# A change to a kernel

A Trainium2 kernel in Tile. Each change is traced through the code before it is run; then its result is given, and at the end why.

## The inputs

From the reference program:

~~~python
D_MODEL = 1024
BATCH = 1
SEQ = 1024
DEPTH = 2
GRID_W = 64
CTX_LEN = 256
HEAD_DIM = 64
ROPE_THETA = 10000.0
NORM_EPS = 1e-6
NEG_INF = -1e30
GLA_HEADS = 4
GLA_DK = 32
GLA_DV = 64
GLA_RANK = 16
GLA_NORMALIZER = 16.0
GLA_CHUNK = 64
GLA_W = GLA_HEADS * GLA_DV
SWA_HEADS = 8
SWA_KV_HEADS = 2
SWA_GROUP = SWA_HEADS // SWA_KV_HEADS
SWA_WINDOW = 128
SWA_BLOCK = 128
SWA_W = SWA_HEADS * HEAD_DIM
RWKV_HEADS = 4
RWKV_N = 64
RWKV_W = RWKV_HEADS * RWKV_N
RWKV_W_RANK = 64
RWKV_A_RANK = 64
RWKV_G_RANK = 128
RWKV_GN_EPS = 64e-5
MIX_W = GLA_W + SWA_W + RWKV_W
D_FF = -(-8 * D_MODEL // (3 * 256)) * 256
GLA_SIZES = (GLA_HEADS * GLA_DK, GLA_HEADS * GLA_DK, GLA_W, GLA_W, GLA_RANK, GLA_RANK)
SWA_SIZES = (SWA_W, SWA_KV_HEADS * HEAD_DIM, SWA_KV_HEADS * HEAD_DIM)
RWKV_SIZES = (RWKV_W, RWKV_W, RWKV_W, RWKV_W_RANK, RWKV_W_RANK, RWKV_A_RANK, RWKV_A_RANK, RWKV_G_RANK)
GLA_COLS = sum(GLA_SIZES)
SWA_COLS = sum(SWA_SIZES)
RWKV_COLS = sum(RWKV_SIZES)
def setup_inputs(seed: int = 0) -> dict:
    key = jax.random.key(seed)
    ks = iter(jax.random.split(key, 40))
    nrm = lambda shape, scale: scale * jax.random.normal(next(ks), shape, jnp.float32)
    L, D = DEPTH, D_MODEL
    shift_base = jnp.array([0.25, 0.5, 0.25], jnp.float32)[None, :, None]
    return {
        'x': nrm((BATCH, SEQ, D), 1.0),
        'c': nrm((BATCH, D), 1.0),
        'ctx': nrm((BATCH, CTX_LEN, D), 1.0),
        'c_ctx': nrm((D,), 1.0),
        'ada_w': nrm((L, D, 6 * D), 0.5 * D ** -0.5),
        'ada_b': nrm((L, 6 * D), 0.02),
        'norm_mix_g': 1.0 + nrm((L, D), 0.05),
        'norm_ffn_g': 1.0 + nrm((L, D), 0.05),
        'w_in': nrm((L, D, IN_COLS), D ** -0.5),
        'w_out': nrm((L, MIX_W, D), MIX_W ** -0.5),
        'gla_decay_w': nrm((L, 2, GLA_RANK, GLA_HEADS * GLA_DK), GLA_RANK ** -0.5),
        'gla_decay_b': nrm((L, 2, GLA_HEADS * GLA_DK), 0.1),
        'gla_norm_g': 1.0 + nrm((L, GLA_DV), 0.05),
        'swa_sink': nrm((L, SWA_HEADS), 0.5),
        'rwkv_shift_w': shift_base + nrm((L, 3, RWKV_COLS), 0.05),
        'rwkv_w0': -1.0 + nrm((L, 2, RWKV_W), 0.5),
        'rwkv_w2': nrm((L, 2, RWKV_W_RANK, RWKV_W), RWKV_W_RANK ** -0.5),
        'rwkv_a0': nrm((L, 2, RWKV_W), 0.1),
        'rwkv_a2': nrm((L, 2, RWKV_A_RANK, RWKV_W), RWKV_A_RANK ** -0.5),
        'rwkv_g2': nrm((L, RWKV_G_RANK, RWKV_W), RWKV_G_RANK ** -0.5),
        'rwkv_k_k': 0.85 + nrm((L, RWKV_W), 0.05),
        'rwkv_k_a': 1.0 + nrm((L, RWKV_W), 0.05),
        'rwkv_r_k': nrm((L, RWKV_HEADS, RWKV_N), 0.1),
        'rwkv_ln_g': 1.0 + nrm((L, RWKV_W), 0.05),
        'rwkv_ln_b': nrm((L, RWKV_W), 0.02),
        'ffn_w_gate': nrm((L, D, D_FF), D ** -0.5),
        'ffn_w_up': nrm((L, D, D_FF), D ** -0.5),
        'ffn_w_down': nrm((L, D_FF, D), D_FF ** -0.5),
        'final_norm_g': 1.0 + nrm((D,), 0.05),
    }
def setup_inputs(seed=0):
    import zlib
    import numpy as np
    out = dict(_drawn_inputs(seed))
    spreads = {}
    factors = {'norm_mix_g': 3.116,
     'gla_decay_b': 8.0,
     'gla_norm_g': 8.0,
     'swa_sink': 64.0,
     'rwkv_w2': 2.917,
     'rwkv_a0': 8.0,
     'rwkv_k_k': 53.413,
     'rwkv_k_a': 5.455,
     'rwkv_ln_g': 8.0,
     'rwkv_ln_b': 45.977,
     'norm_ffn_g': 6.187}
    for name, (base, spread) in spreads.items():
        noise = np.random.default_rng([zlib.crc32(name.encode()), seed]).standard_normal(out[name].shape)
        drawn = base * np.exp(spread * noise) if base else spread * noise
        out[name] = __import__('jax').numpy.asarray(drawn.astype(out[name].dtype))
    for name, factor in factors.items():
        out[name] = (out[name] * factor).astype(out[name].dtype)
    return out
~~~

## The kernel

This version passes the check below. Parts that the changes do not touch are left out, as marked.

~~~python
import math
from contextlib import ExitStack, nullcontext
import numpy as np
import concourse.bass as bass
import concourse.tile as tile
from concourse import mybir
from concourse._compat import with_exitstack
F32 = mybir.dt.float32
F32R = mybir.dt.float32r
U8 = mybir.dt.uint8
I32 = mybir.dt.int32
BF16 = mybir.dt.bfloat16
# ... lines 13 to 27 left out
P = 128
D = 1024
KD = 8
SEQ = 1024
CTX = 256
T = SEQ + CTX
# ... lines 34 to 39 left out
NC = T // 64
# ... lines 41 to 77 left out
def _constants():
# ... lines 79 to 81 left out
    scan = np.ones((128, 512), f)
    scan[:, ::64] = 0.0
# ... lines 84 to 90 left out
    lev = np.zeros((5, 128, 2, 4, 32), f)
    for l in range(1, 6):
        m = (s // 2 ** l == t // 2 ** l) * (s // 2 ** (l - 1) != t // 2 ** (l - 1))
        lev[l - 1, :, 0] = (m * (s < t))[:, None, :]
        lev[l - 1, :, 1] = (m * (s > t))[:, None, :]
    lev = np.ascontiguousarray(lev.transpose(1, 0, 2, 3, 4)).reshape(128, 5 * 256)
    eye32 = np.concatenate([np.eye(32, dtype=f)] * 4, 0)
# ... lines 98 to 102 left out
    cst = np.concatenate([eye, bd, scan, mgr.reshape(128, -1), eye32, swam.reshape(128, -1),
                          lev], 1)
# ... lines 105 to 109 left out
    rope = np.stack([np.cos(ang), np.sin(ang) * sign], 1).astype(f)
# ... lines 111 to 113 left out
for _n, _w in [("eye", 128), ("bd", 128), ("scan", 512), ("mgr", 256), ("eye32", 32),
               ("swam", 256), ("lev", 1280)]:
# ... lines 116 to 119 left out
def block_kernel(ctx: ExitStack, tc: tile.TileContext, a):
    nc = tc.nc
    V, S, G, SY = nc.vector, nc.scalar, nc.gpsimd, nc.sync
    class Tensor:
        t = 0.0
        def matmul(self, out, lhsT, rhs, **kw):
            n, k, m = math.prod(rhs.shape[1:]), lhsT.shape[0], math.prod(lhsT.shape[1:])
            if rhs.dtype == F32:
                self.t += n * 1.06 if k <= 32 else max(130.0 if m <= 64 else 215.0, n * 1.67)
            else:
                self.t += n / 2.4
            return nc.tensor.matmul(out, lhsT, rhs, **kw)
        def transpose(self, *args):
            self.t += 108.0
            return nc.tensor.transpose(*args)
    TE = Tensor()
    def pool_of(name, bufs=1, side="left", space=None):
# ... lines 137 to 152 left out
    eye, ones, bd = C("eye"), C("scan")[:, 1:2], C("bd")
# ... lines 154 to 163 left out
    Dall = [keep.tile([P, 4, NC], F32, name=f"Dall{l}") for l in range(DEPTH)]
# ... lines 165 to 169 left out
    SY.dma_start(cin, a["cc"])
    cs = keep.tile([P, KD, 2], F32, name="cs")
    S.activation(cs.rearrange("p k s -> p s k"), cin, AF.Silu)
    def wide(pool):
        c32 = pool.tile([P, KD, 32], F32, name="c32")
        G.memset(c32, 0.0)
        G.tensor_copy(c32[:, :, 0:2], cs)
# ... lines 177 to 180 left out
    def ada(l, r, pool, pp, tag, bufs, spool, pbufs=1, c32=None):
        ps = pp.tile([P, 512], F32, name="ps_ada", tag=tag, bufs=pbufs)
        for j in range(8) if c32 is None else ():
            acc = pool.tile([P, 2, 256], F32, name="acc_ada", bufs=1)
            for k in range(KD):
# ... lines 186 to 189 left out
                for s in range(2):
                    if k == 0:
                        S.mul(acc[:, s], w[:, 0], cs[:, k, s:s + 1])
                    else:
                        p = spool.tile([P, 512], F32, name="p_ada", tag="tmp", bufs=5)[:, 0:256]
                        S.mul(p, w[:, k % 2], cs[:, k, s:s + 1])
                        G.tensor_tensor(acc[:, s], acc[:, s], p, ALU.add)
# ... lines 197 to 215 left out
        for cb in range(4):
# ... lines 217 to 220 left out
            V.tensor_tensor(dst, src, b.unsqueeze(1).to_broadcast([P, 2, 4]), ALU.add)
        for w_, (sc, nm, rr) in enumerate(((8, "nmix", 0), (32, "nffn", 2))):
            if rr == r:
                g = par[:, l, PC[nm]:PC[nm] + KD]
                V.scalar_tensor_tensor(Am[:, l, w_], mods[:, l, :, sc:sc + KD], 1.0,
                                       g.unsqueeze(1).to_broadcast([P, 2, KD]), ALU.add, ALU.mult)
        yield
    class Norm:
        def __init__(self, x, pool, pp, tag, bufs=1, own=None, apart=False, direct=None):
            self.x, self.pool, self.pp, self.tag, self.bufs, self.own = x, pool, pp, tag, bufs, own or pool
            self.acc, self.apart, self.direct = {}, apart, direct
        def add(self, o, g0, n):
# ... lines 233 to 242 left out
            else:
                S.activation(sq[:, :n], self.x[:, o, g0:g0 + n], AF.Square)
                (G if 0 < o < 5 else V).tensor_tensor(self.acc[g0], self.acc[g0], sq[:, :n], ALU.add)
# ... lines 246 to 251 left out
        def rstd(self, g0, n):
# ... lines 253 to 260 left out
            rb = self.bank("ps_rb")
            for i in range(m):
                TE.matmul(rb[:, i * P:(i + 1) * P], r[:, i:i + 1].to_broadcast([P, P]), eye)
            return rb
        def modulated(self, l, w_, g0, n, h):
            rb = self.rstd(g0, n)
            s = 1 if g0 < CTX else 0
            for k in range(KD):
                t = self.pool.tile([P, 512], F32, name="nt", tag="tmp", bufs=5)
                B = mods[:, l, s, w_ * 24 + k:w_ * 24 + k + 1]
                V.scalar_tensor_tensor(t[:, :n], self.x[:, k, g0:g0 + n], Am[:, l, w_, s, k:k + 1], rb[:, :n],
                                       ALU.mult, ALU.mult)
                S.activation(h[:, k, 0, :n], t[:, :n], AF.Identity, bias=B)
                if k in MG[l, w_]:
                    S.activation(t[:, :n], t[:, :n], AF.Identity, bias=B)
                    G.tensor_tensor(h[:, k, 1, :n], t[:, :n], h[:, k, 0, :n].bitcast(F32), ALU.subtract)
# ... lines 277 to 280 left out
    def split(dst, src):
        S.copy(dst[:, 0], src)
        V.tensor_tensor(dst[:, 1], src, dst[:, 0].bitcast(F32), ALU.subtract)
    def weight(pool, src, bufs=3, raws=2, cut=0):
        raw = pool.tile([P, KD, P], F32, name="w_raw", bufs=raws)
        SY.dma_start(raw, src)
        hl = pool.tile([P, 2, KD, P], F32R, name="w_hl", bufs=bufs)
        for ks in (slice(0, cut), slice(cut, KD)) if cut else (slice(0, KD),):
# ... lines 289 to 310 left out
    d_ab = dram.tile([P, 4, NC, 4, 64], F32, name="d_ab")
# ... lines 312 to 316 left out
    d_gD = dram.tile([P, 2, NC], F32, name="d_gD")
# ... lines 318 to 323 left out
    def in_rwkv(l, h, wpool, pool, bpool, cpool, pp, beside, first):
# ... lines 325 to 328 left out
        H = [slice(0, 64), slice(64, 128)]
# ... lines 330 to 340 left out
        def conv(*names):
            hls, rws = [], []
            for nm in names:
                hls.append(first if nm == COLS[0] and first else weight(wpool, a["w_in"][l, COLS.index(nm)], 2, 1))
                rw = cpool.tile([P, T + 3], F32, name="rw", bufs=2)
                for z in (257, T + 2) if nm in lat_only else (0, 257, T + 2):
                    G.memset(rw[:, z:z + 1], 0.0)
                rws.append(rw)
            for g0, n in GROUPS if first is None else GROUPS[::-1]:
                for nm, hl, rw in zip(names, hls, rws):
# ... lines 351 to 356 left out
                    S.copy(rw[:, g0 + o:g0 + o + n], ps[:, :n])
# ... lines 358 to 369 left out
        def scan_inputs(j, o, t0, n, d):
# ... lines 371 to 377 left out
            for w_, (dst, nm, src) in enumerate(((z, "w0", "lw"), (ta, "a0", "la"))):
# ... lines 379 to 383 left out
            if d == 0:
                V.tensor_tensor_scan(bc[:, :n], C("scan")[:, :n], z[:, :n], 0.0, ALU.mult, ALU.add)
            else:
                V.tensor_tensor_scan(bc[:, :n][:, ::-1], C("scan")[:, :n], z[:, :n][:, ::-1], 0.0, ALU.mult, ALU.add)
            Ep = bpool.tile([P, 8, 65], F32, name="Ep", bufs=1)[:, :m]
            G.memset(Ep[:, :, 0:1] if d == 0 else Ep[:, :, 64:65], 1.0)
# ... lines 390 to 394 left out
            V.tensor_copy(Dall[l][:, u, c0:c0 + m].unsqueeze(2), Ep[:, :, 64:65] if d == 0 else Ep[:, :, 0:1])
            W = bpool.tile([P, 8, 4, 64], F32, name="W", bufs=2)[:, :m]
            G.tensor_tensor(W[:, :, 0, :], kk, ex, ALU.mult)
            if lat_only and t0 < CTX:
                G.memset(W[:, :, 1, :], 0.0)
# ... lines 400 to 405 left out
            G.tensor_tensor(W[:, :, 2, :], c3(z), k_, ALU.mult)
            SY.dma_start(d_ab[:, u, c0:c0 + m], W)
        conv(*COLS[:2])
        for nm in COLS[:9]:
# ... lines 410 to 414 left out
            elif nm == "lg":
# ... lines 416 to 418 left out
                for j in range(2):
                    for o, t0, n in out_pieces:
# ... lines 421 to 423 left out
                        S.copy(gt[:, :n], ps[:, :n])
# ... lines 425 to 458 left out
    def tokens_of(aux, tmp, y, t0, n, dst):
# ... lines 460 to 463 left out
        S.copy(vt[:, :n], pt[:, :n])
        SY.dma_start(dst[:, t0 // P:(t0 + n) // P, :], vt[:, :n].rearrange("p (i c) -> p i c", c=P))
    def in_rest(l, h, cols, wpool, pool, own, ypool, pp, spawn):
# ... lines 467 to 470 left out
        def drain(nm, g0, n, ps):
            y = ypool.tile([P, 512], F32, name="in", bufs=2) if nm in ("gl", "gq", "gk") else tmp("in")
            scale = {"gq": 32.0 ** -0.5, "sq": 0.125}.get(nm[:2])
            if scale is None:
                S.copy(y[:, :n], ps[:, :n])
# ... lines 476 to 493 left out
            else:
                if g0 >= CTX:
                    r0 = g0 - CTX
                    rp = ypool.tile([P, 2, 512], F32, name="rope", bufs=1)
# ... lines 498 to 502 left out
                    G.tensor_tensor(y, y, rp[:, 0, :], ALU.mult)
                    V.tensor_tensor(y, y, t1, ALU.add)
                hl_ = [pool.tile([P, 512], F32R, name="qk_hl", tag="tmp", bufs=5) for _ in range(2)]
                S.copy(hl_[0][:, :n], y[:, :n])
# ... lines 507 to 510 left out
        def in_gla_all():
            dw = own.tile([P, 2, P], F32, name="dw")
            SY.dma_start(dw, a["lora"][l, :, 1280:1536].rearrange("p (d n) -> p d n", d=2))
            for t0 in range(0, T, 256):
                yield from in_gla(l, t0, pool, own, pp, dw)
        for nm in cols:
            hl = weight(wpool, a["w_in"][l, COLS.index(nm)], 2, 1)
            for g0, n in GROUPS:
# ... lines 519 to 521 left out
                for k in range(KD):
                    for i, (wp, hp) in enumerate(PASSES):
# ... lines 524 to 529 left out
    def in_gla(l, t0, pool, own, pp, dw):
        n = 256
        tmp = lambda name: own.tile([P, n], F32, name="gl_" + name)
        gi = own.tile([P, 3, n], F32, name="gi")
# ... lines 534 to 537 left out
        for d in range(2):
# ... lines 539 to 546 left out
            sc = C("scan")[:, :n]
# ... lines 548 to 556 left out
            V.tensor_copy(dD.unsqueeze(2), c3(e)[:, :, end:end + 1])
            SY.dma_start(d_gD[:, d, t0 // 64:(t0 + n) // 64], dD)
            G.tensor_tensor(u, u, gi[:, 2, :], ALU.mult)
# ... lines 560 to 563 left out
            G.tensor_tensor(c3(z), c3(u), dD.unsqueeze(2).to_broadcast([P, n // 64, 64]), ALU.mult)
# ... lines 565 to 567 left out
    def known(at, keys):
        def when():
            ts = [at.get(k) for k in keys if k[1] >= 0]
            return None if None in ts else max(ts, default=0)
        return when
    class Weave:
# ... lines 574 to 576 left out
        def spawn(self, gen, rank=0, lead=0):
            self.jobs.append([rank, TE.t + lead, None, gen])
# ... lines 579 to 608 left out
    def column(mh, t):
        g0 = max(g for g in mh if g <= t * P)
        return mh[g0], slice(t * P - g0, t * P - g0 + P)
    def mixers(ctx_, l, t_first, ins, h, wpool, dpool):
# ... lines 613 to 616 left out
        with pool_of("dr") as ypool, pool_of("fin") as fpool, tc.tile_pool(name="mxp", bufs=1, space=PSUM, reuse_waits="tile") as pp:
            with pool_of("rw", side="right") as rpool, pool_of("gi", side="right") as ipool:
                scanned = rwkv_mixer(l, t_first, rpool, fpool, pp, w.spawn)
                def dense():
                    yield from in_rest(l, h, COLS[9:NCOL - HOLD], wpool, dpool, ipool, ypool, sgp[0], w.spawn)
                    yield scanned
                    yield from in_rest(l, h, COLS[NCOL - HOLD:], wpool, dpool, None, ypool, sgp[0], w.spawn)
# ... lines 624 to 632 left out
    HS = [(slice(h_ * 32, h_ * 32 + 32), slice(h_ * 64, h_ * 64 + 64)) for h_ in range(4)]
    def gla_states(d, t, kt, vt, St, gD, ps_of, into, n=2):
        out = []
        for i, c in enumerate(((0, 1) if d == 0 else (1, 0))[:n]):
            ps = ps_of("ps_gu")[:, 0:64]
            cs = slice(c * 64, c * 64 + 64)
            for hs, vs in HS:
                TE.matmul(ps[hs], kt[cs, hs], vt[cs, vs])
            new = into(i)
            V.scalar_tensor_tensor(new, St, gD[:, d, 2 * t + c:2 * t + c + 1], ps, ALU.mult, ALU.add)
            out.append(new)
            St = new
        return out
    def gla_backward(pool, keep_, ps_of, spawn):
        gD = keep_.tile([P, 2, NC], F32, name="gD")
# ... lines 648 to 650 left out
        def load(t):
            kt = pool.tile([P, P], F32, name="b_kt", bufs=2)
            SY.dma_start(kt, d_gk[:, t, 1])
            vt = pool.tile([P, 256], F32, name="b_vt", bufs=2)
            SY.dma_start(vt, d_gv[:, t])
            return kt, vt
        def gen():
            ahead = load(SIG[0])
            yield GB
            for i, t in enumerate(SIG):
                kt, vt = ahead
                if i + 1 < NT:
                    ahead = load(SIG[i + 1])
# ... lines 664 to 666 left out
        spawn(gen(), 8)
        return gD, Sb
    def gla_mixer(l, t_first, mh, back, pool, late, pp, spawn):
# ... lines 670 to 673 left out
        V.tensor_reduce(own, eye.rearrange("p (h j) -> p h j", h=4), AX.X, ALU.add)
        at = {}
        after = lambda *keys: known(at, keys)
        data = [{} for _ in range(NT)]
        def load(t, nm):
            shape, src = {"kt": ([P, P], d_gk[:, t, 0]), "vt": ([P, 256], d_gv[:, t]),
                          "qk": ([P, 4, P], d_g[:, :, t * P:(t + 1) * P]),
                          "gg": ([P, 2, P], d_gg[:, :, t * P:(t + 1) * P])}[nm]
            tl = pool.tile(shape, F32, name="g_" + nm, bufs=4 if nm == "vt" else 3)
            SY.dma_start(tl, src)
            return tl
        def load_all(t):
            data[t].update({nm: load(t, nm) for nm in (("kt", "vt", "qk") if t >= t_first else ("kt", "vt"))})
        def forward():
            St = pool.tile([P, 64], F32, name="Sz")
            G.memset(St, 0.0)
# ... lines 690 to 692 left out
            for t in range(NT):
                yield after(("o", t - 3))
# ... lines 695 to 698 left out
                if t >= t_first:
                    qk = b["qk"]
                    b["q"] = [pool.tile([P, 4, P], F32, name=f"qb{d}", bufs=3) for d in range(2)]
                    for d in range(2):
                        G.tensor_tensor(b["q"][d], qk[:, 2 * d, :].unsqueeze(1).to_broadcast([P, 4, P]),
                                        own.unsqueeze(2).to_broadcast([P, 4, P]), ALU.mult)
# ... lines 705 to 707 left out
                if t >= t_first:
                    yield 3500
                    pa = pp.tile([P, 2, 256], F32, name="ps_ga", tag="o", bufs=4)
                    at_s = [late.tile([P, 4, 64], F32, name=f"at{d}", bufs=3 - d) for d in range(2)]
                    for d in range(2):
                        pd = pa[:, d].rearrange("p (h n) -> p h n", h=4)
                        for c in range(2):
                            cs = slice(c * 64, c * 64 + 64)
                            TE.matmul(pd[cs], qk[:, 2 * d + 1, cs], b["q"][d][:, :, cs])
                    for d in range(2):
                        pd = pa[:, d].rearrange("p (h n) -> p h n", h=4)
                        V.tensor_tensor(at_s[d], pd, mgr[:, d:d + 1, 64:128].to_broadcast([P, 4, 64]), ALU.mult)
                    G.tensor_tensor(at_s[0], at_s[0], at_s[1], ALU.add)
                    b["at"] = at_s[0]
                at["o" if t < t_first else "f", t] = TE.t + 2800
                yield 1500
        def outputs():
            for t in range(t_first, NT):
                yield after(("f", t))
                b = data[t]
                vt, gg = b["vt"], load(t, "gg")
                po = one("ps_go")
                for c in range(2):
                    cs = slice(c * 64, c * 64 + 64)
                    for h_, (hs, vs) in enumerate(HS):
                        TE.matmul(po[cs, vs], b["q"][0][:, h_, cs], b["Sf"][c], start=(h_ == 0), stop=False,
                                  skip_group_check=True)
                        TE.matmul(po[cs, vs], b["q"][1][:, h_, cs], Sb[:, t, c], start=False, stop=False,
                                  skip_group_check=True)
                    for h_, (hs, vs) in enumerate(HS):
                        TE.matmul(po[cs, vs], b["at"][cs, h_, :], vt[cs, vs], start=False, stop=(h_ == 3),
                                  skip_group_check=True)
                at["o", t] = TE.t
                o = late.tile([P, 4, 64], F32, name="g_o", bufs=2)
                S.copy(o, po.rearrange("p (h v) -> p h v", h=4))
# ... lines 743 to 745 left out
                V.tensor_reduce(ss, sq, AX.X, ALU.add)
                V.tensor_scalar(ss, ss, 1.0 / 64, EPS, ALU.mult, ALU.add)
                rs = rsqrt(late, ss, "g_rs")
                V.tensor_tensor(o, o, rs.unsqueeze(2).to_broadcast([P, 4, 64]), ALU.mult)
                spawn(gated(t, o, gg), 2)
        def gated(t, o, gg):
# ... lines 752 to 756 left out
            m, cs = column(mh, t)
            S.copy(m[:, 0:2, 0, cs], gg)
            G.tensor_tensor(m[:, 0:2, 1, cs], gg, m[:, 0:2, 0, cs].bitcast(F32), ALU.subtract)
        for rank, gen in enumerate((outputs(), forward())):
            spawn(gen, 3 + rank)
    def swa_load(l, t_first, pool, dpool):
# ... lines 763 to 768 left out
        for i, m in ((0, 4), (4, 4), (8, 2)):
            raw = dpool.tile([P, 4, P], F32, name="sv_raw", tag="tmp", bufs=5)[:, :m]
            SY.dma_start(raw, d_sv[:, i:i + m])
            for kv in range(2):
                src, dst = raw[:, :, kv * 64:kv * 64 + 64], sv[:, kv, i:i + m]
                S.copy(dst[:, :, 0], src)
# ... lines 775 to 782 left out
        def load(b):
            bs = slice(b * P, b * P + P)
            q = pool.tile([P, 2, 4, P], F32R, name="q", bufs=2)
            for o in (0, 64):
                for kv in range(2):
                    SY.dma_start(q[o:o + 64, kv].bitcast(F32), d_q[0][kv * 64:kv * 64 + 64, :, bs])
            ql = pool.tile([P, 4, P], F32R, name="ql", bufs=2)
            SY.dma_start(ql.bitcast(F32), d_q[1][:, :, bs])
            qs[b] = q, ql
        load(t_first)
        return kf, sv, mb, eb, qs, load
    def swa_mixer(l, t_first, mh, loaded, pools, pp, spawn):
        early, pool, late = pools
        kf, sv, mb, eb, qs, load = loaded
        sink = par[:, l, PC["sink"]:PC["sink"] + 8]
        at = {}
        after = lambda *keys: known(at, keys)
# ... lines 800 to 802 left out
        def soft():
            yield 1000
            for i, (b, kv, j) in enumerate(items):
                yield after(("e", i - 2), ("w", i - PR))
                if kv == j == 0 and b + 1 < NT:
                    load(b + 1)
                keys = keys_of(b)
                nk = len(keys)
                (q, ql), own = qs[b], slice(kv * 64, kv * 64 + 64)
# ... lines 812 to 825 left out
                for c, t in enumerate(keys):
# ... lines 827 to 834 left out
                V.tensor_reduce(m_, psf[:, :nk * P], AX.X, ALU.max)
# ... lines 836 to 838 left out
                if kv == 1 and j == 3:
                    G.tensor_tensor(mx[:, 2], sink, mx[:, 0], ALU.add)
                    S.activation(mx[:, 2], mx[:, 2], AF.Exp)
                    G.tensor_tensor(mx[:, 1], mx[:, 1], mx[:, 2], ALU.add)
                    V.reciprocal(mx[:, 3], mx[:, 1])
                prs[i] = pr
                at["e", i] = TE.t + 2500
                at["p", i] = TE.t + 4500
        def turn():
            for i, (b, kv, j) in enumerate(items):
                yield after(("p", i), ("v", i - 4 * PT - j + 3 if j == 0 else -1))
                nk = len(keys_of(b))
                if j == 0:
                    pTs[b, kv] = pool.tile([P, 2, 5, 4, P], F32R, name="pT", bufs=PT)
                pT = pTs[b, kv]
                n_ = min(4, nk)
                pt = pp.tile([P, 4, P], F32, name="ps_st", tag="t", bufs=3)
                for c in range(n_):
                    TE.transpose(pt[:, c, :], prs[i][:, c, :], eye)
                split(pT[:, :, 0:n_, j, :], pt[:, :n_, :])
                if nk == 5 and j == 3:
                    yield 300
                    pt = pp.tile([P, 4, P], F32, name="ps_st", tag="t", bufs=3)
                    for c in range(4):
                        TE.transpose(pt[:, c, :], prs[i - 3 + c][:, 4, :], eye)
                    split(pT[:, :, 4], pt)
                at["t", i] = TE.t + 1800
                if j == 3:
                    for c in range(4):
                        at["w", i - c] = TE.t
        def values():
            o_ = None
            for i, (b, kv, j) in enumerate(items):
                if j < 3:
                    continue
                yield after(("t", i))
                keys, pT = keys_of(b), pTs[b, kv]
                po = pp.tile([P, 4, P], F32, name="ps_so", tag="o", bufs=1)
                for c, t in enumerate(keys):
                    TE.matmul(po, sv[:, kv, t].rearrange("p a n -> p (a n)"), pT[:, 0, c], start=(c == 0), stop=False,
                              skip_group_check=True)
                    TE.matmul(po[0:64], sv[:, kv, t, 0], pT[:, 1, c], start=False, stop=(c == len(keys) - 1),
                              skip_group_check=True)
                at["v", i] = TE.t
                if kv == 0:
                    o_ = late.tile([P, 4, P], F32, name="ot", bufs=2)
                    ol = late.tile([P, 4, P], F32, name="ol")
                rows = slice(kv * 64, kv * 64 + 64)
                S.copy(ol[rows], po[64:128])
                S.copy(o_[rows], po[0:64])
                if kv == 1:
                    G.tensor_tensor(o_, o_, ol, ALU.add)
                    pt = pp.tile([P, 4, P], F32, name="ps_rt", tag="t", bufs=3)
                    TE.transpose(pt[0:8, 0, :], mxs[b][:, 3], eye)
                    rt = late.tile([8, P], F32, name="rt", bufs=1)
                    S.copy(rt, pt[0:8, 0, :])
                    yield 800
                    rb = pp.tile([P, 4, P], F32, name="ps_rb", tag="t", bufs=3)
                    for h_ in range(8):
                        TE.matmul(rb[h_ // 4 * 64:h_ // 4 * 64 + 64, h_ % 4, :],
                                  eye[0:8, h_:h_ + 1].to_broadcast([8, 64]), rt)
                    V.tensor_tensor(o_, o_, rb, ALU.mult)
                    m, cs = column(mh, b)
                    S.copy(m[:, 2:6, 0, cs], o_)
                    G.tensor_tensor(m[:, 2:6, 1, cs], o_, m[:, 2:6, 0, cs].bitcast(F32), ALU.subtract)
        for rank, gen in enumerate((values(), turn())):
            spawn(gen, rank)
        spawn(soft(), 6)
        return mxs, after
    def rwkv_mixer(l, t_first, pool, fpool, pp, spawn):
        new = lambda shape, name: pp.tile(shape, F32, name=name, tag="g", bufs=3)
        sc_ = lambda name: pp.tile([P, 4, P], F32, name=name, tag="sc", bufs=2)
# ... lines 911 to 928 stand in the diff
        f2 = lambda ap: ap.rearrange("p u n -> p (u n)")
        at = {}
        after = lambda *keys: known(at, keys)
        batch = [{} for _ in range(NC + 1)]
        def gram(AK, w_, dst):
            ps = new([P, 4, P], "ps_g")
            for u in range(4):
                for hs in H:
# ... lines 937 to 956 stand in the diff
            for d in range(2):
                SY.dma_start(AK[:, 2 * d:2 * d + 2], d_ab[:, 2 * d:2 * d + 2, cc[d]])
            Dt = pool.tile([P, 4], F32, name="Dt", bufs=4)
            for d in range(2):
# ... lines 961 to 994 stand in the diff
                    src = d_v[c % 2 * 64:c % 2 * 64 + 64, c // 2, :]
                    SY.dma_start(VU[0:64, d * 256:(d + 1) * 256], src)
                    s4 = src.rearrange("s (q h n) -> s q h n", q=2, h=2)
                    for hp in range(2):
                        SY.dma_start(vb[H[hp], 2 * d:2 * d + 2, H[hp]], s4[:, :, hp, :])
# ... lines 1000 to 1042 stand in the diff
                tmp = pool.tile([P, 4, 64], F32, name="tmp", bufs=2)
                for hs in H:
                    G.tensor_tensor(tmp[hs], SBD[hs, :, hs], Dt[hs].unsqueeze(2).to_broadcast([64, 4, 64]),
                                    ALU.mult)
                pr_ = sc_("ps_r")
                for u in range(4):
                    TE.matmul(pr_[:, u, :], MP[:, u, :], vb[:, u, :], start=(u == 0), stop=False,
                              skip_group_check=True)
                for u in range(4):
                    TE.matmul(pr_[:, u, :], AK[:, u, 0:2, :].rearrange("p s n -> p (s n)"), SBD[:, u, :],
                              start=False, stop=False, skip_group_check=True)
                V.tensor_copy(R[H[0], :, H[0]], pr_[H[0], :, H[0]])
                S.copy(R[H[1], :, H[1]], pr_[H[0], :, H[1]])
                yield 1200
                for u in range(4):
                    TE.matmul(pr_[H[0], u, :], X[:, u, :], R[:, u, :], skip_group_check=True)
                V.tensor_copy(VU[H[1], :], f2(pr_[H[0]]))
                for hs in H:
                    S.copy(U[hs, :, hs], pr_[H[0], :, hs])
                yield 1500
                ps = sc_("ps_s")
                for u in range(4):
                    TE.matmul(ps[:, u, :], KT[:, u, :], VU[:, u * P:(u + 1) * P])
                for hs in H:
                    V.tensor_tensor(SBD[hs, :, hs], ps[hs, :, hs], tmp[hs], ALU.add)
                at["s", i] = TE.t + 1100
                for u in range(4):
                    TE.matmul(pr_[H[1], u, :], LQ[:, u, 64:128], U[:, u, :], start=False, stop=(u == 3),
                              skip_group_check=True)
                for d in range(2):
                    c = cc[d]
                    if c >= 2 * t_first:
                        o, po = ow[H[c % 2], c // 2, :], f2(pr_[H[1], 2 * d:2 * d + 2, :])
                        if c in done[1 - d]:
                            V.tensor_tensor(o, po, o, ALU.add)
                        else:
                            S.copy(o, po)
                    done[d].add(c)
        def finish(t):
            bg = fpool.tile([P, 4, P], F32, name="bg", bufs=1)
            SY.dma_start(bg, d_bg[:, :, t * P:(t + 1) * P])
            o = ow[:, t, :].rearrange("p (h v) -> p h v", h=4)
            st = fpool.tile([P, 4, 6], F32, name="st", bufs=2)
            ag = fpool.tile([P, 4, 2], F32, name="ag", bufs=2)
            for h_ in range(4):
                V.bn_stats(st[:, h_, :], o[:, h_, :])
                V.bn_aggr(ag[:, h_, :], st[:, h_, :])
            va = fpool.tile([P, 4], F32, name="va", bufs=2)
            V.tensor_scalar(va.unsqueeze(2), ag[:, :, 1:2], GN_EPS, None, ALU.add)
            rs = rsqrt(fpool, va, "rw_rs")
            y = fpool.tile([P, 4, 64], F32, name="fy")
            for h_ in range(4):
                V.tensor_scalar(y[:, h_, :], o[:, h_, :], ag[:, h_, 0:1], rs[:, h_:h_ + 1], ALU.subtract, ALU.mult)
            yield 9000
            pt = new([P, 2, P], "ps_f")
            for j in range(2):
                TE.transpose(pt[:, j, :], y[:, 2 * j:2 * j + 2, :].rearrange("p h v -> p (h v)"), eye)
            z = fpool.tile([P, 2, P], F32, name="z")
            for j in range(2):
                S.activation(z[:, j, :], pt[:, j, :], AF.Identity, bias=pc(l, "lnb", j), scale=pc(l, "lng", j))
            G.tensor_tensor(z, z, bg[:, 0:2, :], ALU.add)
            G.tensor_tensor(z, z, bg[:, 2:4, :], ALU.mult)
            SY.dma_start(d_mix[l][:, 6:8, t * P:(t + 1) * P], z)
        def finish_all():
            last = sorted((max(2 * t + 1, SIGC.index(2 * t), SIGC.index(2 * t + 1)), t) for t in range(t_first, NT))
# ... lines 1108 to 1114 stand in the diff
        raw = wpool.tile([P, KD, P], F32, name="w_raw", bufs=2)
        SY.dma_start(raw, a["w_out"][l, o])
        hl = (hpool or wpool).tile([P, 2, 6, P], F32R, name="w_hl", bufs=2)
        split(hl, raw[:, 2:8])
        return raw, hl
    def out_start(l, t_first, mh, wpool, groups, first, sums, after):
        for i, (g0, n) in enumerate(groups):
            yield after(("p", 8 * i + 7))
            raw = wpool.tile([P, 2, 512], F32, name="w_raw", bufs=2)
            G.tensor_copy(raw[:, 0, 0:1], sums[t_first + i][:, 3, 0:1])
            SY.dma_start(raw[:, :, :n], d_mix[l][:, 6:8, g0:g0 + n])
            for k in range(2):
                split(mh[g0][:, 6 + k], raw[:, k, :n])
        for o in range(2):
            yield OS2
            first.append(out_weight(l, o, wpool))
    def out_first(l, x, mh, first, wpool, w2, pp, groups):
        t0, src = groups[0][0], a["xT"] if l == 0 else d_x
        for o in range(KD - OT):
            for j in range(XA + 1) if o == 0 else (o + XA,):
                if j < KD:
                    if o > 0:
                        G.tensor_copy(x[:, j, t0:t0 + 1], x[:, o - 1, t0:t0 + 1])
                    SY.dma_start(x[:, j, t0:T], src[:, j, t0:T])
            if o == KD - OT - 1:
                for j in range(o + XA + 1, KD):
                    G.tensor_copy(x[:, j, t0:t0 + 1], x[:, o - 1, t0:t0 + 1])
                    SY.dma_start(x[:, j, t0:T], src[:, j, t0:T])
            raw, hl = first[o] if o < 2 else out_weight(l, o, wpool)
            split(w2[:, o], raw[:, 0:2])
            for g0, n in groups:
                s = 1 if g0 < CTX else 0
                ps = pp.tile([P, 512], F32, name="ps_o", bufs=4)
                i = 0
                for k in (6, 7, 2, 3, 4, 5):
                    for wp, mp in PASSES:
                        TE.matmul(ps[:, :n], hl[:, wp, k - 2, :], mh[g0][:, k, mp, :], start=(i == 0), stop=(i == 17))
                        i += 1
                        yield 0
                V.scalar_tensor_tensor(x[:, o, g0:g0 + n], ps[:, :n], mods[:, l, s, 16 + o:17 + o],
                                       x[:, o, g0:g0 + n], ALU.mult, ALU.add)
    def out_tail(l, w2, wpool, hpool):
        hls = {}
        for o in range(KD - OT, KD):
            raw, hls[o] = out_weight(l, o, wpool, hpool)
            split(w2[:, o], raw[:, 0:2])
        return hls
    def out_second(l, x, norm, mh, w2, hls, pp, groups):
        for g0, n in groups:
            s = 1 if g0 < CTX else 0
            for o in range(KD):
                ps = pp.tile([P, 512], F32, name="ps_o", tag="gu", bufs=4)
                wh = [(lambda p_, k=k: hls[o][:, p_, k - 2, :], lambda p_, k=k: mh[g0][:, k, p_, :])
                      for k in (6, 7, 2, 3, 4, 5) if o in hls]
                product(ps, n, wh + [(lambda p_, k=k: w2[:, o, p_, k, :], lambda p_, k=k: mh[g0][:, k, p_, :])
                                     for k in range(2)])
                V.scalar_tensor_tensor(x[:, o, g0:g0 + n], ps[:, :n], mods[:, l, s, 16 + o:17 + o],
                                       x[:, o, g0:g0 + n], ALU.mult, ALU.add)
                norm.add(o, g0, n)
    def ffn(l, x, n1, n2, act, wpool, extra, dpool, pool, pp, groups, ends, beside, then):
        count = 0
        def weight_(src, cut=0):
            nonlocal count
# ... lines 1178 to 1184 left out
        for f0 in range(0, NF, NH):
            gts, wd = [], []
            for f in range(f0, f0 + NH):
# ... lines 1188 to 1198 left out
                for i, (g0, n) in enumerate(groups):
# ... lines 1200 to 1206 left out
                    S.copy(gt[:, 0, g0:g0 + n], sg[:, :n])
# ... lines 1208 to 1237 left out
    def start_mixers(l, t_first, e1, h, wpool, dpool, pools, first=None):
        pp = psum_of(f"sg{l}")[0]
        cpool, px, ex = pools
        def rest_ada(bpool):
            if l == 0:
                c32 = wide(bpool)
                for r in (1, 2):
                    yield from ada(0, r, bpool, pp, "d", 3, dpool, 2, c32)
# ... lines 1246 to 1253 left out
    with ExitStack() as e1:
# ... lines 1255 to 1257 left out
        with pool_of("x0", side="right") as xpool, pool_of("ad0", side="right") as apool, \
                tc.tile_pool(name="st0", bufs=1, space=PSUM, reuse_waits="tile") as pp:
# ... lines 1260 to 1271 left out
    for l in range(DEPTH):
# ... lines 1273 to 1276 left out
        with ExitStack() as e1:
# ... lines 1278 to 1282 left out
            with pool_of("swb", side="right") as early, pool_of("swa", side="right") as pool, \
                    pool_of("swl", side="right") as late, \
                    tc.tile_pool(name="swp", bufs=1, space=PSUM, reuse_waits="tile") as pp:
# ... lines 1286 to 1294 left out
            with pool_of(f"x{l + 1}", side="right") as xpool:
# ... lines 1296 to 1298 left out
                with pool_of("gla", side="right") as pool, \
                        pool_of("gll", side="right") as late, \
                        tc.tile_pool(name="glp", bufs=1, space=PSUM, reuse_waits="tile") as pp:
# ... lines 1302 to 1312 left out
                with tc.tile_pool(name="fn", bufs=1, space=PSUM, reuse_waits="tile") as pn:
                    ef = ExitStack()
                    pp = ef.enter_context(tc.tile_pool(name="fp", bufs=1, space=PSUM, side="right", reuse_waits="tile"))
# ... lines 1316 to 1318 left out
                    with pool_of("fg", side="right") as pool:
                        n2 = Norm(x, dpool, pn, "n", 2, npool, 2, 256 if last else None)
                        def later_ada():
                            if l + 1 < DEPTH:
                                for r in range(3):
                                    yield from ada(l + 1, r, pool, pn, "n", 2, dpool, 2)
                        ends = [(768, 512)] + ([(512, 256), (256, 256)] if last else [(256, 512), (0, 256)])
                        h = {}
                        def then(g0, n):
# ... lines 1328 to 1330 left out
                            rb = n2.rstd(g0, n)
                            rs = dpool.tile([P, 512], F32, name="rs", tag="tmp", bufs=5)[:, :n]
                            S.copy(rs, rb[:, :n])
                            xs = x[:, :, g0:g0 + n]
                            for k in range(KD):
                                S.activation(xs[:, k], xs[:, k], AF.Copy, scale=pc(0, "fin", k))
                                (G if k in PO[g0] else V).tensor_tensor(xs[:, k], xs[:, k], rs, ALU.mult)
# ... lines 1338 to 1352 left out
def _arrays(inputs):
# ... lines 1354 to 1358 left out
    out["cc"] = A(np.stack([f["c"][0], f["c_ctx"]], 0).reshape(2, KD, P).transpose(2, 0, 1))
# ... lines 1360 to 1388 left out
    for l in range(L):
        for d in range(2):
            rows = slice(d * 64, d * 64 + 64)
# ... lines 1392 to 1398 left out
def kernel(**inputs):
    import concourse.bacc as _bacc
    from concourse.bass_utils import run_bass_kernel_spmd as _run
# ... lines 1402 to 1411 left out
~~~

## The check

Each version is built for the chip and then run in the instruction-level simulator with its race detector on. The run must end, and the outputs must be finite and agree with the reference within bounds. A version can fail by a data race, a semaphore race, a deadlock, NaN or inf, wrong values, a read of memory that it has not written, or a refusal by the build. The simulator fills memory that was never written with NaN and refuses most reads of bytes that still belong to an earlier tile. Tile gives a tile its slot at its first write; tiles of one tag take their slots in the order in which the code first writes them, while other ready work may be reordered; a deadlock over slots is found when the kernel is built.

## Change 1, to the kernel above

~~~diff
--- before.py
+++ after.py
@@ -911,18 +911,18 @@
         H = [slice(0, 64), slice(64, 128)]
         mgr = load_const(pool, "mgr").rearrange("p (d n) -> p d n", d=2)
         eye32 = load_const(pool, "eye32")
-        lev = pool.tile([P, 5, 128], U8, name="lev")
+        lev = pool.tile([P, 5, 2, 128], U8, name="lev")
         for i in range(5):
-            lf = pool.tile([P, 2, 64], F32, name="lf")
+            lf = pool.tile([P, 2, 64], F32, name="lf", tag="ld")
             o = CO["lev"][0] + i * 256
             SY.dma_start(lf, a["cst"][:, o:o + 256].rearrange("p (d n) -> p d n", d=2)[:, :, 0:64])
-            V.tensor_copy(lev[:, i, :], lf.rearrange("p d n -> p (d n)"))
+            V.tensor_copy(lev[:, i], lf.rearrange("p d n -> p (d n)").unsqueeze(1).to_broadcast([P, 2, 128]))
         SBD = pool.tile([P, 4, P], F32, name="SBD")
         V.memset(SBD, 0.0)
         R = pool.tile([P, 4, P], F32, name="Rbd")
         U = pool.tile([P, 4, P], F32, name="Ubd")
         Vbd = [pool.tile([P, 4, P], F32, name=f"Vbd{i}") for i in range(2)]
-        XF = [pool.tile([P, 4, 64], F32, name=f"XF{i}") for i in range(2)]
+        XF = [pool.tile([P, 2, 4, 64], F32, name=f"XF{i}") for i in range(2)]
         for t_ in (R, U, *Vbd, *XF):
             G.memset(t_, 0.0)
         done = [set(), set()]
@@ -937,20 +937,23 @@
                     TE.matmul(ps[hs, u, :], AK[hs, u, w_, :], AK[hs, u, 0:2, :].rearrange("p s n -> p (s n)"))
             V.tensor_tensor(dst.rearrange("p (d q) n -> p d q n", d=2), ps.rearrange("p (d q) n -> p d q n", d=2),
                             mgr.unsqueeze(2).to_broadcast([P, 2, 2, P]), ALU.mult)
-        blocks = [(u, slice(r, r + 32), slice(r % 64, r % 64 + 32)) for u in range(4) for r in (0, 32, 64, 96)]
+        blocks = [(c, u, slice(r, r + 32), slice(r % 64, r % 64 + 32))
+                  for c in range(2) for u in range(4) for r in (0, 32, 64, 96)]
+        f3 = lambda ap: ap.rearrange("p c u n -> p (c u n)")
+        lv_ = lambda lv: lev[:, lv - 1].rearrange("p c n -> p (c n)")
         def level(lv, LQ, X, XT):
-            py = new([P, 4, 32], "ps_y")
-            for u, rs, cs in blocks:
-                TE.matmul(py[rs, u, :], LQ[rs, u, cs], XT[rs, u, :])
-            y = pool.tile([P, 4, 32], F32, name="y", bufs=4)
+            py = new([P, 2, 4, 32], "ps_y")
+            for c, u, rs, cs in blocks:
+                TE.matmul(py[rs, c, u, :], LQ[rs, c, u, cs], XT[rs, c, u, :])
+            y = pool.tile([P, 2, 4, 32], F32, name="y", bufs=2)
             S.copy(y, py)
-            yield 1000
-            pz = new([P, 4, 32], "ps_w")
-            for u, rs, cs in blocks:
-                TE.matmul(pz[rs, u, :], y[rs, u, :], X[rs, u, :])
-            V.copy_predicated(f2(X), lev[:, lv - 1, :], f2(pz))
-            V.transpose(f2(XT), f2(X))
             yield 1200
+            pz = new([P, 2, 4, 32], "ps_w")
+            for c, u, rs, cs in blocks:
+                TE.matmul(pz[rs, c, u, :], y[rs, c, u, :], X[rs, c, u, :])
+            V.copy_predicated(f3(X), lv_(lv), f3(pz))
+            V.transpose(f3(XT), f3(X))
+            yield 1500
         def load(i):
             b, cc = batch[i], (i, SIGC[i])
             AK = pool.tile([P, 4, 4, 64], F32, name="AK", bufs=4)
@@ -961,34 +964,65 @@
                 G.tensor_copy(Dt[:, 2 * d:2 * d + 2].unsqueeze(2), Dall[l][:, 2 * d:2 * d + 2, cc[d]:cc[d] + 1])
             b.update(cc=cc, AK=AK, Dt=Dt)
         def prep_a():
-            load(0)
-            for i in range(NC):
-                yield after(("s", i - 3))
-                b = batch[i]
-                if i + 1 < NC:
-                    load(i + 1)
-                AK = b["AK"]
-                X = pool.tile([P, 4, 32], F32, name="X", bufs=2)
-                XT = pool.tile([P, 4, 32], F32, name="XT", bufs=2)
-                G.tensor_copy(X, eye32.unsqueeze(1).to_broadcast([P, 4, 32]))
-                LQ = pool.tile([P, 4, P], F32, name="LQ", bufs=3)
-                gram(AK, 3, LQ)
-                ld = pool.tile([P, 4, 32], F32, name="ld")
+            for m in range(NC // 2):
+                yield after(("s", 2 * m - 3), ("x", 2 * m - 1))
+                load(2 * m)
+                load(2 * m + 1)
+                two = [batch[2 * m + c] for c in range(2)]
+                yield 3000
+                X = pool.tile([P, 2, 4, 32], F32, name="X")
+                XT = pool.tile([P, 2, 4, 32], F32, name="XT")
+                G.tensor_copy(f3(X).rearrange("p (u n) -> p u n", n=32), eye32.unsqueeze(1).to_broadcast([P, 8, 32]))
+                LQ = pool.tile([P, 2, 4, P], F32, name="LQ", bufs=2)
+                for c, b in enumerate(two):
+                    gram(b["AK"], 3, LQ[:, c])
+                ld = pool.tile([P, 2, 4, 32], F32, name="ld", tag="ld")
                 for r in range(0, 128, 32):
-                    S.copy(ld[r:r + 32], LQ[r:r + 32, :, r % 64:r % 64 + 32])
-                V.copy_predicated(f2(X), lev[:, 0, :], f2(ld))
-                V.transpose(f2(XT), f2(X))
-                yield 3400
+                    S.copy(ld[r:r + 32], LQ[r:r + 32, :, :, r % 64:r % 64 + 32])
+                V.copy_predicated(f3(X), lv_(1), f3(ld))
+                V.transpose(f3(XT), f3(X))
+                yield 3800
                 for lv in range(2, 4):
                     yield from level(lv, LQ, X, XT)
-                b.update(LQ=LQ, X=X, XT=XT)
-                at["a", i] = TE.t + 900
+                for b in two:
+                    b.update(LQ=LQ, X=X, XT=XT)
+                at["a", m] = TE.t + 900
         def prep_b():
+            for m in range(NC // 2):
+                yield after(("a", m), ("s", 2 * m - 3))
+                LQ, X, XT = (batch[2 * m][n] for n in ("LQ", "X", "XT"))
+                for lv in range(4, 6):
+                    yield from level(lv, LQ, X, XT)
+                xf = XF[m % 2]
+                for r in (0, 32, 64, 96):
+                    (S.copy if r < 64 else G.tensor_copy)(xf[r:r + 32, :, :, r % 64:r % 64 + 32], X[r:r + 32])
+                ab = [(h, c, v, d) for c in range(2) for v in range(2) for d in range(2) for h in (0, 64)]
+                py = new([P, 2, 2, 32], "ps_y6")
+                for h, c, v, d in ab:
+                    ra, rb = (h, h + 32) if d == 0 else (h + 32, h)
+                    TE.matmul(py[rb:rb + 32, c, v, :], LQ[ra:ra + 32, c, 2 * d + v, rb % 64:rb % 64 + 32],
+                              XT[ra:ra + 32, c, 2 * d + v, :])
+                y = pool.tile([P, 2, 2, 32], F32, name="y6")
+                S.copy(y, py)
+                yield 1000
+                pz = new([P, 2, 2, 32], "ps_w6")
+                for h, c, v, d in ab:
+                    ra, rb = (h, h + 32) if d == 0 else (h + 32, h)
+                    TE.matmul(pz[ra:ra + 32, c, v, :], y[rb:rb + 32, c, v, :], X[rb:rb + 32, c, 2 * d + v, :])
+                for h in (0, 64):
+                    for d in range(2):
+                        ra, rb = (h, h + 32) if d == 0 else (h + 32, h)
+                        (V.tensor_copy if d == 0 else S.copy)(
+                            xf[ra:ra + 32, :, 2 * d:2 * d + 2, rb % 64:rb % 64 + 32], pz[ra:ra + 32])
+                for c in range(2):
+                    batch[2 * m + c].update(X=xf[:, c], LQ=LQ[:, c])
+                    at["x", 2 * m + c] = TE.t + 1000
+        def prep_c():
             for i in range(NC):
-                yield after(("a", i), ("s", i - 2))
+                yield after(("a", i // 2), ("s", i - 2))
                 b = batch[i]
-                cc, Dt, AK, LQ, X, XT = (b[n] for n in ("cc", "Dt", "AK", "LQ", "X", "XT"))
-                VU = pool.tile([P, 512], F32, name="VU", bufs=3)
+                cc, Dt, AK = (b[n] for n in ("cc", "Dt", "AK"))
+                VU = pool.tile([P, 512], F32, name="VU", bufs=2)
                 vb = Vbd[i % 2]
                 for d in range(2):
                     c = cc[d]
@@ -1000,43 +1034,20 @@
                 Ke = pool.tile([P, 4, P], F32, name="Ke")
                 G.tensor_tensor(Ke, AK[:, :, 2:4, :].rearrange("p u w n -> p u (w n)"),
                                 Dt.unsqueeze(2).to_broadcast([P, 4, P]), ALU.mult)
-                yield from level(4, LQ, X, XT)
                 MP = pool.tile([P, 4, P], F32, name="MP", bufs=2)
                 gram(AK, 2, MP)
-                yield 0
-                yield from level(5, LQ, X, XT)
-                xf = XF[i % 2]
-                for r in (0, 32, 64, 96):
-                    (S.copy if r < 64 else G.tensor_copy)(xf[r:r + 32, :, r % 64:r % 64 + 32], X[r:r + 32])
-                ab = [(h, v, d) for v in range(2) for d in range(2) for h in (0, 64)]
-                py = new([P, 2, 32], "ps_y6")
-                for h, v, d in ab:
-                    ra, rb = (h, h + 32) if d == 0 else (h + 32, h)
-                    TE.matmul(py[rb:rb + 32, v, :], LQ[ra:ra + 32, 2 * d + v, rb % 64:rb % 64 + 32],
-                              XT[ra:ra + 32, 2 * d + v, :])
-                y = pool.tile([P, 2, 32], F32, name="y6")
-                S.copy(y, py)
+                yield 1000
                 pt = new([P, 4, P], "ps_kt")
                 for u in range(4):
                     TE.transpose(pt[:, u, :], Ke[:, u, :], eye)
                 KT = pool.tile([P, 4, P], F32, name="KT", bufs=2)
                 S.copy(KT, pt)
-                yield 300
-                pz = new([P, 2, 32], "ps_w6")
-                for h, v, d in ab:
-                    ra, rb = (h, h + 32) if d == 0 else (h + 32, h)
-                    TE.matmul(pz[ra:ra + 32, v, :], y[rb:rb + 32, v, :], X[rb:rb + 32, 2 * d + v, :])
-                for h in (0, 64):
-                    for d in range(2):
-                        ra, rb = (h, h + 32) if d == 0 else (h + 32, h)
-                        (V.tensor_copy if d == 0 else S.copy)(
-                            xf[ra:ra + 32, 2 * d:2 * d + 2, rb % 64:rb % 64 + 32], pz[ra:ra + 32])
-                b.update(VU=VU, vb=vb, KT=KT, MP=MP, X=xf)
-                at["b", i] = TE.t + 900
+                b.update(VU=VU, vb=vb, KT=KT, MP=MP)
+                at["c", i] = TE.t + 1000
         ow = fpool.tile([P, NT, 256], F32, name="ow")
         def scan():
             for i in range(NC):
-                yield after(("b", i), ("s", i - 1))
+                yield after(("x", i), ("c", i), ("s", i - 1))
                 b = batch[i]
                 cc, Dt, AK, KT, LQ, MP, X, VU, vb = (
                     b[n] for n in ("cc", "Dt", "AK", "KT", "LQ", "MP", "X", "VU", "vb"))
@@ -1108,7 +1119,7 @@
             for i, t in last:
                 yield after(("s", i))
                 yield from finish(t)
-        for rank, gen in enumerate((scan(), prep_b(), prep_a(), finish_all())):
+        for rank, gen in ((0, scan()), (1, prep_c()), (2, prep_b()), (2.5, prep_a()), (3, finish_all())):
             spawn(gen, rank, LEAD[l])
         return after(("s", NC - 1))
     def out_weight(l, o, wpool, hpool=None):
~~~

### Trace

1. Hunks in order.
 - `lev` becomes `[P, 5, 2, 128]` U8. `lf` moves to tag `"ld"`, and its copy broadcasts over a new axis c.
 - `XF` tiles become `[P, 2, 4, 64]`.
 - `blocks`, `f3`, `lv_` and `level` gain c. `y` goes from `bufs=4` to `bufs=2`; PSUM tiles `ps_y` and `ps_w` of tag `"g"` become `[P, 2, 4, 32]`.
 - `prep_a` runs over 10 pairs. `X`, `XT` drop to one slot, `LQ` is `[P, 2, 4, P]` with `bufs=2`, and `ld` doubles.
 - `prep_b` keeps levels 4, 5 and 6 in pairs and sets `at["x", i]`. New `prep_c` has VU, vb, Ke, MP, KT and sets `at["c", i]`; VU goes from `bufs=3` to `bufs=2`.
 - `scan` waits on x and c instead of b. Spawn ranks become 0, 1, 2, 2.5, 3.

2. Mask layout. The constant holds (d, 4, 32) per level, and `[:, :, 0:64]` keeps two of the four, so `lf` flattens to d, q, 32: 128 columns, which is u*32+n. `lev[:, i]` is `[P, 2, 128]` and its source is `.unsqueeze(1).to_broadcast([P, 2, 128])`, so both c halves get the same bytes. `lv_(lv)` gives 256 columns in order c, u, n. `f3(X)` and `f3(pz)` have 256 in the same order. Is one mask right for both c? The halves are two steps of the same four units u, so the direction of each u is the same. The masks agree.

3. Tag `"ld"`, one slot sized to 1024 bytes. Five `lf` tiles are each written by a DMA and read by the `V.tensor_copy` in the same trip. Then `ld` of m=0 is written by four `S.copy` and read by `V.copy_predicated(f3(X), lv_(1), f3(ld))` before the next yield. Every old tile's last read is traced before the next tile's first write. The four copies cover partitions 0 to 127 and all of `[2, 4, 32]`, so nothing in `ld` is unwritten when read.

4. `level`. For c=0, u=0, r=32: `py[32:64, 0, 0, :]` takes K=32 from partitions 32 to 63. Row tile r writes quadrant r only. The Trainium skill's PSUM page says that two row tiles of one tiling mode writing one bank × quadrant, with no synchronization between them, collide; here each quadrant has one row tile. Both c share a 1 KiB tile in one bank. Each matmul is a group of its own (default flags), and a `first_mm` clears bits, not data, so earlier columns survive. 32 products cover all 256 columns of all 128 partitions. `S.copy(y, py)` and `copy_predicated` thus read written bytes. `V.transpose(f3(XT), f3(X))` is `[128, 256]`; its 32x32 blocks coincide with the (c, u) blocks, as the skill's transpose paths describe for VectorE.

5. `prep_a` first trips. m=0: keys -3 and -1 are skipped, so it runs; loads 0 and 1. m=1 waits on `("x", 1)`. m=2 waits on s 1 and x 3. m=9 waits on s 15 and x 17. `prep_b` m waits on a m and s 2m-3; `prep_c` i on a i//2 and s i-2; `scan` i on x i, c i, s i-1. Can these close a cycle? Scan 1 needs x 1 (prep_b 0, needing a 0) and c 1 (a 0, s -1 skipped). Then a 1 needs x 1; x 3 needs a 1; a 2 needs s 1 and x 3; scan 2 and 3 need x 3, c 2 (s 0) and c 3 (s 1). For m=9, scan 15 needs x 15 from prep_b 7, which needs s 11. Every key points to earlier work, so no cycle. The removed `("b", i)` key has no waiter left in the printed lines: the finish waits and the returned `after(("s", NC - 1))` use s.

6. Single-slot `X` and `XT`. X of m is last read in prep_b m by the copies to `xf` and the `ps_w6` matmuls, all traced before `at["x", 2 * m + c]`. prep_a m+1 waits on `("x", 2 * m + 1)` in its own numbering, so its first `G.tensor_copy` into X is traced after them. The batch entry `X` is replaced by `xf[:, c]`, and no one reads `XT` afterwards. That also makes prep_a and prep_b alternate, so at most one `level` is open at a time, and `y` with two slots suffices.

7. `LQ`, two slots. m=2 takes the slot of m=0, whose last reader is scan 1: `LQ[:, u, 64:128]`, issued after `at["s", i]` is set. Could prep_a slip between? There is no yield between that assignment and those matmuls, and prep_a 2 waits on s 1, so the reads are traced first. In general m takes the slot of m-2, last read in scan 2m-3, the awaited key. prep_b reads the whole tile from `batch[2 * m]` before its final `update` puts in the slices; scan waits for x and so sees `LQ[:, c]`.

8. AK and Dt, four slots. Load 2m takes the slot of 2m-4, load 2m+1 that of 2m-3. `s 2m-3` covers scan's AK and Dt reads, and prep_c 2m-3 was needed by that scan. m=1 loads 2 and 3 into free slots.

9. VU with two slots. VU i is first written by the DMA of prep_c i, after s i-2; VU i-2 is last read by `KT`/`VU` matmuls ahead of `at["s", i]`. Rows 64 to 127 are written by scan's `V.tensor_copy(VU[H[1], :], ...)` before `ps_s`. KT, MP (two slots) and `Vbd[i % 2]` follow the same wait. `Ke` has one slot and its transposes precede the next trip. VU's slot wait at the head of the SY queue waits only on work traced earlier, so it cannot hold up its own cause.

10. Level 6. d=0, h=0: ra=0, rb=32, so `py[32:64, c, v]` comes from row tile 0; d=1: `py[0:32]` from row tile 32. Quadrants 64 and 96 likewise: one row tile each. All four quadrants and all c, v are filled before `S.copy(y, py)`. `pz[ra]` comes from row tile rb, again one per quadrant. `xf[ra:ra + 32, :, 2 * d:2 * d + 2, ...]` and `pz[ra:ra + 32]` are both `[32, 2, 2, 32]`. The other off-diagonal blocks stay zero from the `G.memset` over XF. Pool copies touch only SBUF (`X` to `xf`); the PSUM reads are on V and S.

11. `XF[m % 2]` at m=2 overwrites data of steps 0 and 1; prep_b 2 waits on s 1, and scan 1's X matmuls precede that key. Scan gets `xf[:, c]`, `[P, 4, 64]`, the shape it used before.

12. Tag `"g"`, three banks: each `ps_g`, `ps_y`, `ps_w`, `ps_kt`, `ps_y6`, `ps_w6` is written and drained with no yield between. The largest is 2 KiB, one bank.

13. Space per partition: lev +640, XF +2048, LQ 6144 to 8192 (+2048), VU 6144 to 4096 (-2048), y6 +256. X, XT and y are equal, and lf plus ld is equal at 1024. Net +2944 bytes. The total cannot be formed because `pool_of` and the other pools are left out; this remains a residual risk. The Weave body is left out too, so how it treats rank 2.5 is not shown.

14. Weighing: every slot reuse has its last reader traced first and every mask and shape matches. The riskiest new access is the single-slot `X`, closed by `yield after(("s", 2 * m - 3), ("x", 2 * m - 1))`. What is left is the 2944 bytes of growth. The forecast is a pass, with a refusal for space as the main alternative.

Verdict before the run: it passes the check (chance of passing: 83 in 100).

### Result

The version passed the check. It also gave the right result on a Trainium2 chip.

## Why change 1 passed

A near version deadlocked:

~~~text
DeadlockException: Deadlock detected!
Tile rope_3375 (needed by I-3376, InstDMACopy from kernel.py::498) is waiting for a slot of tag 'rope' (without tag= or offset=, a tile's tag is its name) of pool 'dr' (bufs=1); all of that tag's slots are held by rope_3105.
Tile X_2617 (needed by I-2619, InstTensorCopy from kernel.py::975) is waiting for a slot of tag 'X' (without tag= or offset=, a tile's tag is its name) of pool 'rw' (bufs=1); all of that tag's slots are held by X_2220.
[cut]
~~~

From that version to this one:

~~~diff
--- before.py
+++ after.py
@@ -966,5 +966,5 @@
         def prep_a():
             for m in range(NC // 2):
-                yield after(("s", 2 * m - 3))
+                yield after(("s", 2 * m - 3), ("x", 2 * m - 1))
                 load(2 * m)
                 load(2 * m + 1)
~~~

The weakest place is `X = pool.tile([P, 2, 4, 32], F32, name="X")`, which has one slot where the old tile had `bufs=2`. The X of pair m is made in `prep_a`, but `prep_b` reads it later: in levels 4 and 5, in the copies into `xf`, and in the `ps_w6` matmuls. Only then is `at["x", 2 * m + c]` set. The next pair's first write of X is safe if it is traced after those reads.

The line that ensures this is `yield after(("s", 2 * m - 3), ("x", 2 * m - 1))`. At m=1 the first key is s -1, which `known` skips, so x 1 alone holds the trip back.

The near version lacks that key. Its m=1 trip could be traced while `prep_b` still had reads of pair 0's X to trace. The message shows a tile of this tag, X_2617, needed by I-2619 (InstTensorCopy, likely `G.tensor_copy(f3(X)...)`), waiting for the only slot, held by X_2220. The printed message does not show where the loop closes. One candidate is the first-write order of tag `"g"`, if the `ps_y` tiles of the next pair, which need its X, are traced before the last ones of `prep_b`. The `rope` wait is likely a consequence; the message does not give its link.

The deciding rule is one live tile per slot, in traced first-write order. It comes from the check's statement and the message.

The trace in hindsight. The forecast was right. Step 6 decided it: it named the single-slot `X`, its last readers in `prep_b`, and the x key as the line that keeps the next `G.tensor_copy` behind them; step 14 ranked it first. The near version's message confirms that this is the risk. The growth recounts to 640 + 2048 + 2048 - 2048 + 256 = 2944 bytes, as in step 13. The result settles its open doubts: the space fits, and rank 2.5 is accepted by the Weave body, which is left out. Step 9's remark on a slot wait at the head of the SY queue rested on an unproved general claim; the pass found no such deadlock here.

To carry over. When a change reduces a tile tag to one slot while one generator creates the tile and another reads it, check that the creator's wait names a key set after the reader's last read, and test it at the first trips where other keys are skipped.
